# Re-timing the sample tokens' weighted value sums and their final layer norm in the shared event plan

A Trainium2 kernel in raw Bass, reviewed for correctness before it was run.

## The reference

~~~python
import math
import jax, jax.numpy as jnp
from jax import lax
import numpy as np
D_MODEL = 1024
BATCH = 1
SEQ = 512
DEPTH = 1
DEC_BATCH = 8
DEC_SEQ = 1
PAST_LEN = 4096
PAGE_SIZE = 128
PLE_DIM = 256
A_WIDTH = D_MODEL
A_GROUPS = 8
A_GROUP_DIM = A_WIDTH // A_GROUPS
A_CHUNK = 128
GLA_HEADS = 4
GLA_DK = D_MODEL // 2 // GLA_HEADS
GLA_DV = D_MODEL // GLA_HEADS
GLA_RANK = 16
GLA_TAU = 16.0
GLA_CHUNK = 16
PEER_HEADS = 8
PEER_NKEYS = 128
PEER_N = PEER_NKEYS * PEER_NKEYS
PEER_DKEY = 256
PEER_TOPK = 16
PEER_BLOCK = 128
DEEPNORM_ALPHA = (2.0 * DEPTH) ** 0.25
DEEPNORM_BETA = (8.0 * DEPTH) ** -0.25
LN_EPS = 1e-5
IN_SIZES = (A_WIDTH, A_WIDTH, GLA_HEADS * GLA_DK, GLA_HEADS * GLA_DK, GLA_HEADS * GLA_DV, GLA_HEADS * GLA_DV, GLA_RANK, D_MODEL, D_MODEL)
IN_COLS = sum(IN_SIZES)
kernel_name = 'hybrid_gmlp_gla_peer_decoder_step'
def _layernorm(x, g, b):
    xf = x.astype(jnp.float32)
    mu = jnp.mean(xf, axis=-1, keepdims=True)
    var = jnp.mean(jnp.square(xf - mu), axis=-1, keepdims=True)
    return ((xf - mu) * lax.rsqrt(var + LN_EPS) * g + b).astype(x.dtype)
def _chunk_spatial_gate(u, v, w_s, b_s):
    bsz, L, _ = v.shape
    c = min(L, A_CHUNK)
    n = L // c
    mask = jnp.tril(jnp.ones((c, c), dtype=bool))
    w = jnp.where(mask, w_s[:, :c, :c], 0)
    vc = v.reshape(bsz, n, c, A_GROUPS, A_GROUP_DIM)
    z = jnp.einsum('gts,bnsgd->bntgd', w, vc) + b_s[:, :c].T[:, :, None]
    return u * z.reshape(bsz, L, A_WIDTH)
def _gla_chunk(S, qkvg):
    q, k, v, g = qkvg
    c = q.shape[1]
    b = jnp.cumsum(g, axis=1)
    o_inter = jnp.einsum('bthk,bhkv->bthv', q * jnp.exp(b), S)
    mask = jnp.tril(jnp.ones((c, c), dtype=bool))[None, :, :, None, None]
    diff = b[:, :, None] - b[:, None, :]
    decay = jnp.where(mask, jnp.exp(jnp.minimum(diff, 0.0)), 0.0)
    att = jnp.einsum('bthk,bshk,btshk->bhts', q, k, decay)
    o = o_inter + jnp.einsum('bhts,bshv->bthv', att, v)
    b_last = b[:, -1]
    S_new = jnp.exp(b_last)[..., None] * S + jnp.einsum('bshk,bshv->bhkv', k * jnp.exp(b_last[:, None] - b), v)
    return S_new, o
def _gla(q, k, v, g, S0):
    bsz, L = q.shape[:2]
    c = math.gcd(L, GLA_CHUNK)
    n = L // c
    def to_chunks(t):
        return jnp.moveaxis(t.reshape(bsz, n, c, *t.shape[2:]), 1, 0)
    S_fin, o = lax.scan(_gla_chunk, S0, (to_chunks(q), to_chunks(k), to_chunks(v), to_chunks(g)))
    o = jnp.moveaxis(o, 0, 1).reshape(bsz, L, GLA_HEADS, GLA_DV)
    return o, S_fin
def _peer(x, w_q, keys, u_tab, v_tab):
    bsz, L, d = x.shape
    T = bsz * L
    blk = math.gcd(T, PEER_BLOCK)
    half = PEER_DKEY // 2
    keys_f = keys.astype(jnp.float32)
    def block(xb):
        q = (xb @ w_q).reshape(blk, PEER_HEADS, 2, half).astype(jnp.float32)
        mu = jnp.mean(q, axis=-1, keepdims=True)
        q = (q - mu) * lax.rsqrt(jnp.mean(jnp.square(q - mu), axis=-1, keepdims=True) + LN_EPS)
        s = jnp.einsum('thpd,hpnd->thpn', q, keys_f)
        s1, i1 = lax.top_k(s[:, :, 0], PEER_TOPK)
        s2, i2 = lax.top_k(s[:, :, 1], PEER_TOPK)
        cand = (s1[..., :, None] + s2[..., None, :]).reshape(blk, PEER_HEADS, PEER_TOPK * PEER_TOPK)
        sc, ci = lax.top_k(cand, PEER_TOPK)
        e1 = jnp.take_along_axis(i1, ci // PEER_TOPK, axis=-1)
        e2 = jnp.take_along_axis(i2, ci % PEER_TOPK, axis=-1)
        idx = e1 * PEER_NKEYS + e2
        gate = jax.nn.softmax(sc, axis=-1)
        h = jax.nn.gelu(jnp.einsum('thkd,td->thk', u_tab[idx], xb).astype(jnp.float32))
        w = (gate * h).astype(xb.dtype)
        return jnp.einsum('thk,thkd->td', w, v_tab[idx])
    y = lax.map(block, x.reshape(T // blk, blk, d))
    return y.reshape(bsz, L, d)
def _layer(x, p, S0, w_in, w_s, b_s, ln_v_g, ln_v_b, w_gk, b_gk, gla_norm_g, w_br_a, w_br_b, w_o,
           ln1_g, ln1_b, peer_wq, peer_keys, peer_u, peer_v, ln2_g, ln2_b, w_pe, w_pg):
    bsz, L, _ = x.shape
    proj = x @ w_in
    splits = np.cumsum(IN_SIZES)[:-1].tolist()
    ua, va, q, k, v, r, gk_low, g_a, g_b = jnp.split(proj, splits, axis=-1)
    va_n = _layernorm(jax.nn.gelu(va), ln_v_g, ln_v_b)
    y_a = _chunk_spatial_gate(jax.nn.gelu(ua), va_n, w_s, b_s)
    qf = q.reshape(bsz, L, GLA_HEADS, GLA_DK).astype(jnp.float32) * (GLA_DK ** -0.5)
    kf = k.reshape(bsz, L, GLA_HEADS, GLA_DK).astype(jnp.float32)
    vf = v.reshape(bsz, L, GLA_HEADS, GLA_DV).astype(jnp.float32)
    log_a = jax.nn.log_sigmoid((gk_low @ w_gk + b_gk).astype(jnp.float32)).reshape(bsz, L, GLA_HEADS, GLA_DK) / GLA_TAU
    o, S_new = _gla(qf, kf, vf, log_a, S0.astype(jnp.float32))
    o = o * lax.rsqrt(jnp.mean(jnp.square(o), axis=-1, keepdims=True) + LN_EPS) * gla_norm_g.astype(jnp.float32)
    y_b = jax.nn.silu(r) * o.reshape(bsz, L, GLA_HEADS * GLA_DV).astype(x.dtype)
    m = jax.nn.sigmoid(g_a) * (y_a @ w_br_a) + jax.nn.sigmoid(g_b) * (y_b @ w_br_b)
    x1 = _layernorm(DEEPNORM_ALPHA * x + m @ w_o, ln1_g, ln1_b)
    x2 = _layernorm(DEEPNORM_ALPHA * x1 + _peer(x1, peer_wq, peer_keys, peer_u, peer_v), ln2_g, ln2_b)
    x3 = x2 + (p @ w_pe) * jax.nn.sigmoid(x2 @ w_pg)
    c = min(L, A_CHUNK)
    return x3, S_new, va_n[:, L - c:]
def setup_inputs(seed: int = 0) -> dict:
    key = jax.random.key(seed)
    ks = jax.random.split(key, 32)
    def nrm(k, shape, scale):
        return jax.random.normal(k, shape, jnp.float32) * scale
    return {
        'x_prompt': nrm(ks[0], (BATCH, SEQ, D_MODEL), 1.0),
        'x_sample': nrm(ks[1], (DEC_BATCH, DEC_SEQ, D_MODEL), 1.0),
        'state_gla': nrm(ks[2], (DEPTH, DEC_BATCH, GLA_HEADS, GLA_DK, GLA_DV), 0.5),
        'p_prompt': nrm(ks[3], (DEPTH, BATCH, SEQ, PLE_DIM), 1.0),
        'p_sample': nrm(ks[4], (DEPTH, DEC_BATCH, DEC_SEQ, PLE_DIM), 1.0),
        'w_in': nrm(ks[5], (DEPTH, D_MODEL, IN_COLS), D_MODEL ** -0.5),
        'w_s': nrm(ks[6], (DEPTH, A_GROUPS, A_CHUNK, A_CHUNK), A_CHUNK ** -0.5),
        'b_s': 1.0 + nrm(ks[7], (DEPTH, A_GROUPS, A_CHUNK), 0.1),
        'ln_v_g': 1.0 + nrm(ks[8], (DEPTH, A_WIDTH), 0.05),
        'ln_v_b': nrm(ks[9], (DEPTH, A_WIDTH), 0.02),
        'w_gk': nrm(ks[10], (DEPTH, GLA_RANK, GLA_HEADS * GLA_DK), GLA_RANK ** -0.5),
        'b_gk': nrm(ks[11], (DEPTH, GLA_HEADS * GLA_DK), 0.1),
        'gla_norm_g': 1.0 + nrm(ks[12], (DEPTH, GLA_DV), 0.05),
        'w_br_a': nrm(ks[13], (DEPTH, A_WIDTH, D_MODEL), A_WIDTH ** -0.5),
        'w_br_b': nrm(ks[14], (DEPTH, GLA_HEADS * GLA_DV, D_MODEL), (GLA_HEADS * GLA_DV) ** -0.5),
        'w_o': nrm(ks[15], (DEPTH, D_MODEL, D_MODEL), DEEPNORM_BETA * D_MODEL ** -0.5),
        'ln1_g': 1.0 + nrm(ks[16], (DEPTH, D_MODEL), 0.05),
        'ln1_b': nrm(ks[17], (DEPTH, D_MODEL), 0.02),
        'peer_wq': nrm(ks[18], (DEPTH, D_MODEL, PEER_HEADS * PEER_DKEY), D_MODEL ** -0.5),
        'peer_keys': nrm(ks[19], (DEPTH, PEER_HEADS, 2, PEER_NKEYS, PEER_DKEY // 2), (PEER_DKEY // 2) ** -0.5),
        'peer_u': nrm(ks[20], (DEPTH, PEER_N, D_MODEL), D_MODEL ** -0.5),
        'peer_v': nrm(ks[21], (DEPTH, PEER_N, D_MODEL), DEEPNORM_BETA),
        'ln2_g': 1.0 + nrm(ks[22], (DEPTH, D_MODEL), 0.05),
        'ln2_b': nrm(ks[23], (DEPTH, D_MODEL), 0.02),
        'w_pe': nrm(ks[24], (DEPTH, PLE_DIM, D_MODEL), PLE_DIM ** -0.5),
        'w_pg': nrm(ks[25], (DEPTH, D_MODEL, D_MODEL), D_MODEL ** -0.5),
    }
def reference(x_prompt, x_sample, state_gla, p_prompt, p_sample, w_in, w_s, b_s, ln_v_g, ln_v_b, w_gk, b_gk,
              gla_norm_g, w_br_a, w_br_b, w_o, ln1_g, ln1_b, peer_wq, peer_keys, peer_u, peer_v, ln2_g, ln2_b,
              w_pe, w_pg):
    yp, ys = x_prompt, x_sample
    gla_p, gla_s, cv_p, cv_s = [], [], [], []
    for i in range(DEPTH):
        params = (w_in[i], w_s[i], b_s[i], ln_v_g[i], ln_v_b[i], w_gk[i], b_gk[i], gla_norm_g[i], w_br_a[i],
                  w_br_b[i], w_o[i], ln1_g[i], ln1_b[i], peer_wq[i], peer_keys[i], peer_u[i], peer_v[i],
                  ln2_g[i], ln2_b[i], w_pe[i], w_pg[i])
        s0_prompt = jnp.zeros((x_prompt.shape[0], GLA_HEADS, GLA_DK, GLA_DV), jnp.float32)
        yp, sp, vp = _layer(yp, p_prompt[i], s0_prompt, *params)
        ys, ss, vs = _layer(ys, p_sample[i], state_gla[i], *params)
        gla_p.append(sp)
        gla_s.append(ss)
        cv_p.append(vp)
        cv_s.append(vs)
    return (yp, ys, jnp.stack(gla_p), jnp.stack(gla_s), jnp.stack(cv_p), jnp.stack(cv_s))
_drawn_inputs = setup_inputs
def setup_inputs(seed=0):
    import zlib
    import numpy as np
    out = dict(_drawn_inputs(seed))
    spreads = {}
    factors = {'ln_v_b': 2.857, 'ln2_b': 3.224}
    for name, (base, spread) in spreads.items():
        noise = np.random.default_rng([zlib.crc32(name.encode()), seed]).standard_normal(out[name].shape)
        drawn = base * np.exp(spread * noise) if base else spread * noise
        out[name] = __import__('jax').numpy.asarray(drawn.astype(out[name].dtype))
    for name, factor in factors.items():
        out[name] = (out[name] * factor).astype(out[name].dtype)
    return out
~~~

## The kernel before

This version failed with a data race:

~~~text
RaceCondition: Single-core race (core 0)
READ(at31624_30_78) without proper synchronization with prior op WRITE(at31624_30_78) that updates v_in4 to 880, but this READ only waited on v_in4 >= 864. The prior op is SDMA packets on SWDGE queue 0 (qPoolDynamic) engines 0,1,2,3,4,5,6,7,8,9,10,11,12,13,14,15 (#913 on engine 0).
Prior Instruction I-4151 :  PL DMACopy out=[dt.float32@at31624_30_78_set:[[1024, 128], [1, 1024]]] in=[dt.float32@in_v_tab_set:[[1024, 16384], [1, 1024]], dt.uint32@idxV1_set+4:[[32, 128], [1, 1]], R[Pool_last_index_4149]] queue=qPoolDynamic mode=Copy oob_is_err=True cce_op=AluOpType.bypass single_packet=False ant_dge_precooked=False  update:S[v_in4]+=16
Current Instruction I-15096 :  PE Matmult wait:S[v_in7]>=864 out=[dt.float32@Y_set:[[1024, 32], [1, 512]]] in=[dt.float32@at31624_30_78_set:[[1024, 128], [1, 512]], dt.float32@at36744_35_83_set+96:[[1024, 128], [1, 32]]] start_tensor_calc=False stop_tensor_calc=False tile_size=(128, 32) tile_position=(0, 0) 
~~~

Parts that the change does not touch are left out, as marked.

~~~python
import math
from contextlib import ExitStack
import concourse.bass as bass
from concourse import mybir
F32 = mybir.dt.float32
U32 = mybir.dt.uint32
ALU = mybir.AluOpType
ACT = mybir.ActivationFunctionType
AX = mybir.AxisListType
D = 1024
T, S = 512, 8
N = T + S
NT = T // 128
KC = D // 128
G = 8
H, DK, DV, RANK = 4, 128, 256, 16
PH, NK, TOPK = 8, 128, 16
SLOTS = PH * TOPK
EPS = 1e-5
ALPHA = 2.0 ** 0.25
TAU = 16.0
NEG = -3.0e38
BC = 256
BLOCKS = [f"{name}{i}" for name, width in (("q", H * DK), ("k", H * DK), ("v", D), ("va", D), ("ua", D), ("r", D),
                                           ("ga", D), ("gb", D), ("bra", D), ("brb", D)) for i in range(width // BC)]
TILES = ((0, 1), (2, 3, NT))
NG = (256, 256 + S)
CW = 256 + S
RING = 3
ROUTE_PARTS = 7
AHEAD = 4
UB, VB = 6, 8
LAG = 4
PAIR = 2 * TOPK
ITERS = NT * PH
SAMPLE_ROUTES_AT = 21
SAMPLE_DOTS_AT, SAMPLE_SUMS_AT = 26, 28
REST_AT = {0: 18, 1: 20, 2: 27, NT: 30}
def group(j):
    return 0 if j < 2 else 1
def rows(j):
    return 128 if j < NT else S
def cols(j):
    return slice(128 * j, 128 * j + rows(j))
def local(j):
    return slice(128 * (j % 2), 128 * (j % 2) + 128) if j < NT else slice(256, CW)
def columns(g, name):
    return [("job", g, name, i, c) for i in range(2 if name in ("q", "k") else 4) for c in range(2)]
def natural(g, name, i):
    return [("job", g, name, i, j) for j in TILES[g]]
def weave(a, b):
    out, done = [], 0
    for i, e in enumerate(a):
        out.append(e)
        upto = (i + 1) * len(b) // len(a)
        out += b[done:upto]
        done = upto
    return out
def mixers(g):
    j0, j1 = TILES[g][:2]
    q = columns(g, "q")
    out = [("job", g, "low", 0)] + q[:2] + [("job", g, "decay", h) for h in range(H)] + [("soft", g)] + q[2:]
    out += [("scan", g)] + columns(g, "k")
    v = [natural(g, "v", i) for i in range(4)]
    out += v[0] + [("decays", j0)] + v[1] + [("decays", j1)] + v[2] + ([("decays", NT)] if g else []) + v[3]
    r = columns(g, "r")
    att, o, kv, ot = ({j: [("job", g, name, i, j) for i in range(2)] for j in TILES[g]} for name in ("att", "o", "kv", "ot"))
    out += [att[j0][0], r[0], o[j0][0], kv[j0][0], att[j0][1], r[1], r[2], o[j0][1], kv[j0][1], att[j1][0], r[3], r[4],
            o[j1][0], kv[j1][0], ("rms", j0), att[j1][1], r[5], r[6], o[j1][1], kv[j1][1], r[7], ("rms", j1)]
    gb = columns(g, "gb")
    gb = gb[4:] + gb[:4]
    if g:
        out += ot[j0] + ot[j1] + [("job", g, "sk", 0, NT)]
        for h in range(H):
            out += [("head", h)] + [("job", g, "outer", h, pair) for pair in range(4)] + [("job", g, "os", h, NT)]
            out += gb[2 * h:2 * h + 2]
        out += [("rms", NT)] + ot[NT]
    else:
        out += ot[j0] + gb[:1] + ot[j1] + gb[1:]
    out += columns(g, "brb")
    for i in range(3):
        out += natural(g, "va", i)
    out += natural(g, "va", 3)
    ua = columns(g, "ua")
    vln = [("vln", j, part) for j in TILES[g] for part in range(2)]
    out += weave(ua, vln)
    out += weave(columns(g, "ga"), [("job", g, "z", half, j) for j in TILES[g] for half in range(2)])
    out += columns(g, "bra")
    return out
def out_rows(g):
    return [("job", g, "wo", i, j) for i in range(4) for j in TILES[g]]
def queries(g):
    return [("job", g, "wq", i, j) for i in range(PH) for j in TILES[g]]
def cost(e):
    if e[0] == "job":
        return {"low": 1.5, "decay": 1.0, "wo": 3.8, "wq": 3.8, "att": 1.2, "o": 1.6, "kv": 1.0, "ot": 1.0, "z": 2.0,
                "outer": 1.4, "os": 3.2, "sk": 1.0, "t1": 1.0, "t2": 1.0}.get(e[2], 3.6)
    return 1.0
def spread_over(events, first, last):
    table, total, run = {}, sum(cost(e) for e in events), 0.0
    start = first[0] * TOPK + first[1]
    n = last[0] * TOPK + last[1] - start + 1
    for e in events:
        at = start + min(int(run / total * n), n - 1)
        table.setdefault(divmod(at, TOPK), []).append(e)
        run += cost(e)
    return table
def turn(g, name, j):
    return [("job", g, name, half, j) for half in range(2)]
def rest(j):
    return turn(1, "t2", j) + [("job", 1, w, s, j) for s in range(4) for w in ("pg", "pe")]
def choice(j, h):
    parts = [("route", j, h, part) for part in range(ROUTE_PARTS)]
    return parts[:2] + [("q turn", j, h), ("scores", j, h)] + parts[2:]
def choices_at():
    table = {}
    def put(events, step, slots):
        for e, k in zip(events, slots):
            table.setdefault(divmod(TOPK * step + k, TOPK), []).append(e)
    for r in range(1, ITERS):
        if r == 1:
            put(choice(0, 1), -1, (1, 2, 2, 3, 4, 5, 6, 7, 8))
        elif r == 2:
            put(choice(0, 2), -1, (9, 10, 11, 12, 13, 14, 16, 18, 20))
        elif r - 3 in range(SAMPLE_ROUTES_AT - 1, SAMPLE_ROUTES_AT + 2):
            put(choice(*divmod(r, PH)), r - 3, (8, 9, 10, 11, 12, 13, 14, 15, 15))
        elif r == 2 * PH:
            put(choice(*divmod(r, PH)), r - 3, (7, 9, 10, 11, 13, 15, 16, 18, 20))
        else:
            put(choice(*divmod(r, PH)), r - 3, (2, 4, 8, 9, 12, 14, 16, 18, 20))
    for half in range(2):
        put(choice(NT, half), SAMPLE_ROUTES_AT + half, (0, 1, 2, 3, 4, 5, 6, 7, 7))
    put([("samples",)], SAMPLE_ROUTES_AT + 1, (7,))
    return table
def plan():
    x1 = [[("x1", j, part) for part in range(2)] for j in range(NT + 1)]
    wo, wq = out_rows(0), queries(0)
    out = mixers(0) + wo[:7] + x1[0][:1] + wo[7:] + x1[0][1:] + turn(0, "t1", 0) + wq[:1]
    out += choice(0, 0)
    out += x1[1] + turn(0, "t1", 1) + wq[1:2]
    second = out_rows(1) + [e for j in TILES[1] for e in x1[j]]
    second += [e for j in TILES[1] for e in turn(1, "t1", j)]
    wq2 = queries(1)
    behind = spread_over(wq[2:] + mixers(1) + second + wq2[:1], (-1, 0), (13, 6))
    behind.update(spread_over(wq2[1:], (13, 10), (15, 15)))
    for j, at in REST_AT.items():
        for k, e in enumerate(rest(j)):
            behind.setdefault((at, k + 2), []).append(e)
            if e[2] == "pe":
                behind.setdefault((at, k + 4), []).append(("take", e))
    choices = choices_at()
    for n in range(-1, ITERS + 2):
        for k in range(TOPK if n <= ITERS else LAG):
            if n == SAMPLE_DOTS_AT and k % 2 == 0:
                out.append(("sample dot", k // 2))
            if n == SAMPLE_SUMS_AT and k == 0:
                out.append(("sample weights",))
            if n == SAMPLE_SUMS_AT and k in (3, 11):
                out += [("job", 1, "ssum", s, k // 8) for s in range(2)]
            if n == SAMPLE_SUMS_AT and k in (13, 15):
                out.append(("x2", NT, k // 2 - 6))
            if n + 1 < ITERS:
                out.append(("dots", n + 1, k))
            if PH < n < ITERS and n % PH == 1 and k in (5, 7):
                out.append(("x2", n // PH - 1, k // 2 - 2))
            if n in range(ITERS) and k == 1:
                out.append(("gelu", n))
            if n in range(ITERS) and k == 3:
                out.append(("weights", n))
                if n % 2:
                    out.append(("spread", n // 2))
            d = TOPK * (n - 1) + k - 3 - LAG
            if d % 4 == 0 and d in range(ITERS * TOPK):
                out.append(("sums", *divmod(d, TOPK)))
            b = (TOPK * (n - SAMPLE_DOTS_AT) + k + 1) // 2
            if k % 2 and b in range(S):
                out += [("job", 1, "row", b, s) for s in range(2)]
            out += choices.get((n, k), [])
            out += behind.get((n, k), [])
    out += [("x2", NT - 1, part) for part in range(2)] + rest(NT - 1)
    return out
PLAN = plan()
JOB = {e: n for n, e in enumerate(e for e in PLAN if e[0] == "job")}
ON_DVE = ("kv", "ot", "outer", "brb", "z", "bra", "wo", "pe", "row", "ssum")
ACT_DONE = {e: n + 1 for n, e in enumerate(e for e in JOB if e[2] not in ON_DVE)}
DVE_DONE = {e: n + 1 for n, e in enumerate(e for e in JOB if e[2] in ON_DVE)}
JOB_AT = list(JOB)
BANKS = 3
FIRST = 32 - S
def stream_of(g):
    order = [(name, 2 if name in ("q", "k") else 4) for name in ("q", "k", "v", "r", "gb", "brb", "va", "ua", "ga", "bra")]
    out = [(g, name, i) for name, n in order for i in ((2, 3, 0, 1) if name == "gb" else range(n))]
    out += [(g, "wo", i, half) for i in range(2) for half in range(2)]
    return out + [(g, "wq", i, half) for i in range(PH // 2) for half in range(2)]
STREAM = stream_of(0) + stream_of(1)
AT = {b: s for s, b in enumerate(STREAM)}
def last_job(b):
    return max(n for e, n in JOB.items() if e[1:3] == b[:2] and e[3] // (2 if b[1] in ("wo", "wq") else 1) == b[2])
def numbers(keys):
    return {k: n for n, k in enumerate(keys)}
ROUTE = numbers(e[1:3] for e in PLAN if e[0] == "route" and e[3] == 0)
LN = numbers(e[:2] for e in PLAN if e[0] in ("vln", "x1", "x2") and e[2] == 0)
X2 = numbers(e[1] for e in PLAN if e[0] == "x2" and e[2] == 0)
REST = numbers(e[4] for e in PLAN if e[0] == "job" and e[2:4] == ("pe", 3))
PT_IN = {j: sum(16 if i == NT else 128 for i in list(REST)[:REST[j] + 1]) for j in REST}
U_SAMPLE, V_SAMPLE = (SAMPLE_DOTS_AT + 1) * TOPK, (SAMPLE_SUMS_AT - 1) * TOPK
def u_number(n, k):
    before = k // 2 + 1 if n == SAMPLE_DOTS_AT + 1 else S if n > SAMPLE_DOTS_AT else 0
    return n * TOPK + k + before
def u_sample(b):
    return U_SAMPLE + 3 * b
def v_number(n, k):
    before = 4 * (1 + k // 8) if n == SAMPLE_SUMS_AT - 1 else S if n >= SAMPLE_SUMS_AT else 0
    return n * TOPK + k + before
def v_sample(b):
    return V_SAMPLE + b % 4 + 12 * (b // 4)
def tokens_of(k):
    return 8 * (k % 4) + k // 4
def decoder_step(nc, x_all, x_t, state, p_t, w_blk, w_gkl, w_gk, b_gk, ws_t, ws0, b_s, lnv_g, lnv_b, gn_g,
                 w_o, ln1_g, ln1_b, w_q, keys_t, u_tab, v_tab, ln2_g, ln2_b, w_pe, w_pg,
                 y_all, st_p, st_s, cv_p, cv_s):
    with ExitStack() as ctx:
        def sem(name):
            return ctx.enter_context(nc.semaphore(name))
        def tensor(name, shape, dt=F32):
            return ctx.enter_context(nc.sbuf_tensor(name, shape, dt))
        WORDS = 51944
        base = -(-nc.sbuf_base // 32) * 32
        tensor("arena", [128, WORDS])
        assert nc.sbuf_base == base + 4 * WORDS, (nc.sbuf_base, base)
        placed = []
        def at(off, *shape, dtype=F32):
            n = math.prod(shape)
            assert off + n <= WORDS, (off, n)
            placed.append(off)
            t = nc.alloc_sbuf_tensor_at(f"at{off}_{len(placed)}", [128, *shape], dtype, offset=base + 4 * off)
            return t[(slice(None),) * (1 + len(shape))]
        place = [0]
        def room(n):
            place[0] += n
            return place[0] - n
        def take(*shape):
            return at(room(math.prod(shape)), *shape)
        TW = KC * CW
        O_RING = room(RING * 2048)
        ring = [at(O_RING + 2048 * i, KC, BC) for i in range(RING)]
        ring_wide = [at(O_RING + 2048 * i, KC // 2, 512) for i in range(RING)]
        keysT = take(2 * PH, NK)
        O_X1 = room((NT + 1) * D)
        x1 = at(O_X1, NT + 1, D)
        O_LNA = room(2 * D)
        lna_g, lna_b = at(O_LNA, D), at(O_LNA + D, D)
        qS = at(O_LNA, 2, 256)
        ln2g, ln2b = take(D), take(D)
        wsT = take(G, 128)
        Sst = take(H, DV)
        gkl, wgk = take(CW)[0:RANK], take(H * DK)[0:RANK]
        gl = take(KC, RANK)
        bsrow = take(G * 128)[0:1]
        ubuf = [take(D) for _ in range(UB)]
        vbuf = [take(D) for _ in range(VB)]
        wpadV = [take(PAIR, 32) for _ in range(2)]
        Q = [take(PH, 256) for _ in range(2)]
        onehot = take(2, TOPK, TOPK)
        scores = onehot.rearrange("p a b c -> p (a b c)")[:, 0:2 * NK].rearrange("p (a b) -> p a b", a=2)
        cand = onehot.rearrange("p a b c -> p (a b c)")[:, 2 * NK:2 * NK + TOPK * TOPK]
        qT = take(2, 128)
        O_X, O_QK, O_R = room(TW), room(TW), room(TW)
        xT, qkT, rT = (at(o, KC, CW) for o in (O_X, O_QK, O_R))
        gbT, x1T, uaT = qkT, qkT, rT
        O_L = room(2592)
        logT, gaT = at(O_L, H, CW), at(O_L, KC, CW)
        Ep, Em = at(O_L + H * CW, H, 128), at(O_L + H * CW + 512, H, 128)
        o_at = O_L + H * CW
        oN = [at(o_at, H, DV), at(O_X1 + 2 * D, H, DV)]
        attS, knat = at(o_at + 1024, 2, 128), at(o_at + 1280, 2, 128)
        knatS = at(o_at + 1024, H, 128)[0:S]
        kpad = at(O_L, S, 128)[0:S]
        S0 = at(O_X1 + 2 * D, S, DV)
        mask, ones = take(128), take(128)
        aP = take(128)
        assert place[0] == WORDS, place[0]
        wpg = [at(O_RING, KC, 512), at(O_QK, KC, 512)]
        sg, pT = at(O_RING + 4096, D), at(O_RING + 5120, 2, 128)
        wpe = at(O_X, 2, D)
        x2T = at(O_L, KC, 128)
        idxS, gatesS = at(O_L + 1024, 2, TOPK, dtype=U32), at(O_L + 1056, 2, TOPK)
        idxT, gateT = at(O_L + 1088, PAIR, dtype=U32), at(O_L + 1120, PAIR)
        wpad = at(O_L + 1280, S, S)
        hS, aS = (at(O_L + 1344 + S * i, S) for i in range(2))
        hS2 = at(O_L + 1376, 2, S)
        def values(j):
            return x1[:, 2 + j % 2, :] if j < NT else x1[:, NT, :]
        def q_of(j, h):
            return Q[j % 2][:, h, :] if j < NT else qS[:, h, :]
        ident = tensor("ident", [128, 128])
        idx = tensor("idx", [128, AHEAD, TOPK], U32)
        gates = tensor("gates", [128, AHEAD, TOPK])
        wgt, wT = tensor("wgt", [128, 2, PAIR]), tensor("wT", [128, 2, PAIR])
        idxV = [tensor(f"idxV{i}", [128, PAIR], U32) for i in range(4)]
        vals, e12 = (tensor(n, [128, 2, TOPK]) for n in ("vals", "e12"))
        abf = vals
        inds, abu = (tensor(n, [128, 2, TOPK], U32) for n in ("inds", "abu"))
        indf = tensor("indf", [128, 2, TOPK])
        top, ex, iota16 = (tensor(n, [128, TOPK]) for n in ("top", "ex", "iota16"))
        topi = tensor("topi", [128, TOPK], U32)
        iotau = tensor("iotau", [128, TOPK], U32)
        hraw, hact = (tensor(n, [128, 2, TOPK]) for n in ("hraw", "hact"))
        bnR, mvR = tensor("bnR", [128, 2, 6]), tensor("mvR", [128, 2, 2])
        sdR, rsR = tensor("sdR", [128, 2]), tensor("rsR", [128, 2])
        bn, mv = ([tensor(f"{n}{i}", [128, *shape]) for i in range(2)] for n, shape in (("bn", (2, 6)), ("mv", (2,))))
        sd, rs = ([tensor(f"{n}{i}", [128, 1]) for i in range(2)] for n in ("sd", "rs"))
        ss, sdO = tensor("ss", [128, 2, H]), tensor("sdO", [128, H])
        soft = tensor("soft", [128, 3])
        bgk, gng = tensor("bgk", [128, H]), tensor("gng", [128, 2])
        mid = tensor("mid", [128, NT, 2, H])
        fac = tensor("fac", [128, NT + 1, H])
        egT = tensor("egT", [128, H, S])
        w00 = tensor("w00", [S, G])
        dg, bs0 = tensor("dg", [S, G, S]), tensor("bs0", [1, G, S])
        qpad = tensor("qpad", [128, S, S])
        Y = ctx.enter_context(nc.psum_tensor("Y", [128, 2, 512], F32))
        PJ = ctx.enter_context(nc.psum_tensor("PJ", [128, BANKS, 512], F32))
        R = ctx.enter_context(nc.psum_tensor("R", [128, 512], F32))
        XD = ctx.enter_context(nc.psum_tensor("XD", [128, 1024], F32))
        x_in = [sem(f"x_in{i}") for i in range(KC // 2)]
        x2_in, gl_in, small_in, row_in, ws_in = (sem(n) for n in ("x2_in", "gl_in", "small_in", "row_in", "ws_in"))
        blk_in = [sem(f"blk_in{i}") for i in range(RING)]
        lnv_in, ln1_in, ln2_in, keys_in = (sem(n) for n in ("lnv_in", "ln1_in", "ln2_in", "keys_in"))
        xr_in = [sem(f"xr_in{j}") for j in range(NT + 1)]
        wpg_in, wpe_in, pt_in = sem("wpg_in"), sem("wpe_in"), sem("pt_in")
        s0_in, s0_out = sem("s0_in"), sem("s0_out")
        const_ok, cst_v, pool_chain, act_chain, dve_chain = (sem(n) for n in (
            "const_ok", "cst_v", "pool_chain", "act_chain", "dve_chain"))
        pj_done, pj_act, pj_dve = sem("pj_done"), sem("pj_act"), sem("pj_dve")
        soft_part, mid_ok, fac_ok, ent_ok, e_ok, qk_ok = (sem(n) for n in (
            "soft_part", "mid_ok", "fac_ok", "ent_ok", "e_ok", "qk_ok"))
        att_ok, s_ok, ms_ok, sdo_ok, on_ok, kpad_ok, s0_new = (sem(n) for n in (
            "att_ok", "s_ok", "ms_ok", "sdo_ok", "on_ok", "kpad_ok", "s0_new"))
        var_ok, sd_ok, vn_ok, m_ok, x1_ok, x2_ok = (sem(n) for n in ("var_ok", "sd_ok", "vn_ok", "m_ok", "x1_ok", "x2_ok"))
        varr_ok, sdr_ok, nmr_ok, qn_ok, qt_done, qt_ok, s_done, sc_ok, exp_in, exp_ok, route_ok, idxv_ok = (sem(n) for n in (
            "varr_ok", "sdr_ok", "nmr_ok", "qn_ok", "qt_done", "qt_ok", "s_done", "sc_ok", "exp_in", "exp_ok", "route_ok", "idxv_ok"))
        u_in = [sem(f"u_in{i}") for i in range(UB)]
        v_in = [sem(f"v_in{i}") for i in range(VB)]
        u_used, v_used, h_ok, g_ok, w_ok, wpv_ok, ap_ok, y_done, y_read = (sem(n) for n in (
            "u_used", "v_used", "h_ok", "g_ok", "w_ok", "wpv_ok", "ap_ok", "y_done", "y_read"))
        hs_ok, gs_ok, wpad_ok, ids_ok = (sem(n) for n in ("hs_ok", "gs_ok", "wpad_ok", "ids_ok"))
        x3_ok, cv_out, stp_out, y_out = (sem(n) for n in ("x3_ok", "cv_out", "stp_out", "y_out"))
        block = ctx.enter_context(nc.Block())
        @block.sync
        def _(sp):
            def load_block(s):
                b = STREAM[s]
                if s >= RING:
                    sp.wait_ge(pj_done, last_job(STREAM[s - RING]) + 1)
                if b[1] == "wo":
                    sp.dma_start(ring_wide[s % RING], w_o[b[2]][:, 4 * b[3]:4 * b[3] + 4, :]).then_inc(blk_in[s % RING], 16)
                elif b[1] == "wq":
                    sp.dma_start(ring_wide[s % RING], w_q[b[2]][:, 4 * b[3]:4 * b[3] + 4, :]).then_inc(blk_in[s % RING], 16)
                else:
                    sp.dma_start(ring[s % RING], w_blk[BLOCKS.index(f"{b[1]}{b[2]}")]).then_inc(blk_in[s % RING], 16)
# ... lines 362 to 393 left out
            for s, b in enumerate(STREAM):
                both.setdefault(last_job(b), []).append(s)
            rest_order = list(REST)
            for e in PLAN:
                if e[0] == "job":
# ... lines 399 to 429 left out
                    if e[2:4] == ("pe", 3):
# ... lines 431 to 438 left out
                        else:
                            natural_order = y_all[cols(j), :].rearrange("(j c i) d -> c j i d", j=4, c=4)
                            for c in range(4):
                                sp.dma_start(natural_order[c], x1[32 * c:32 * c + 32, j, :]).then_inc(y_out, 16)
                elif e[0] == "vln" and e[2] == 1:
                    j = e[1]
                    if j >= 3:
# ... lines 446 to 459 left out
        def _(pool):
# ... lines 461 to 481 left out
            for n in range(-1, ITERS + 2):
# ... lines 483 to 486 left out
                for k in range(TOPK if n <= ITERS else LAG):
                    if n == SAMPLE_DOTS_AT and k % 2 == 0:
                        gather_u(u_sample(k // 2), idxT[:, FIRST + k // 2:FIRST + k // 2 + 1])
                    if n + 1 < ITERS:
# ... lines 491 to 494 left out
                    if i == 0:
                        pool.wait_ge(idxv_ok, m // 2 + 1)
                    if m == SAMPLE_SUMS_AT - 1 and i % 8 == 0:
                        for b in range(i // 2, i // 2 + 4):
                            gather_v(v_sample(b), idxT[:, FIRST + b:FIRST + b + 1])
# ... lines 500 to 502 left out
        def _(act):
# ... lines 504 to 508 left out
            def evacuate(e):
# ... lines 510 to 533 left out
                elif name == "va":
                    p = rows(c)
                    if g and i == 0:
                        act.wait_ge(s0_out, 16 * H)
                    act.activation(values(c)[0:p, BC * i:BC * i + BC], src[0:p, 0:BC], ACT.Gelu_apprx_tanh).then_inc(pj_act, 1)
# ... lines 539 to 633 left out
            for e in PLAN:
# ... lines 635 to 642 left out
                elif what == "rms":
# ... lines 644 to 646 left out
                    act.activation(sdO[0:p, :], ss[0:p, j % 2, :], ACT.Sqrt).then_inc(sdo_ok, 1)
                elif what in ("vln", "x1", "x2") and args[1] == 0:
                    p, i = rows(args[0]), int(what == "x2")
                    act.wait_ge(var_ok, LN[what, args[0]] + 1)
                    act.activation(sd[i][0:p, :], mv[i][0:p, 1:2], ACT.Sqrt).then_inc(sd_ok, 1)
# ... lines 652 to 661 left out
                elif what == "spread":
                    spread(*args)
                elif what == "sample dot" and args[0] == S - 1:
                    act.wait_ge(hs_ok, 1)
                    act.activation(aS, hS, ACT.Gelu_apprx_tanh).then_inc(gs_ok, 1)
        @block.vector
        def _(v):
# ... lines 669 to 743 left out
            def layernorm(what, j, part):
                p, i = rows(j), int(what == "x2")
                t = values(j)[0:p] if what == "vln" else x1[0:p, j, :]
                if part == 0:
# ... lines 748 to 751 left out
                    elif j == NT:
                        v.wait_ge(pj_dve, DVE_DONE["job", 1, "ssum", 1, 1])
                    else:
                        v.wait_ge(y_done, j + 1)
# ... lines 756 to 762 left out
                loaded, n, gain, shift, done = {
                    "vln": (lnv_in, 32 * (group(j) + 1), lna_g, lna_b, vn_ok),
                    "x1": (ln1_in, 32 * (group(j) + 1), lna_g, lna_b, x1_ok),
                    "x2": (ln2_in, 32, ln2g, ln2b, x2_ok)}[what]
                v.wait_ge(sd_ok, LN[what, j] + 1)
                link(v.reciprocal(rs[i][0:p, :], sd[i][0:p, :]))
# ... lines 769 to 773 left out
            def combine(e):
# ... lines 775 to 825 left out
                if name == "row":
# ... lines 827 to 836 left out
                    return
                if name == "ssum":
                    t = x1[0:S, NT, 512 * i:512 * i + 512]
                    if c:
                        v.wait_ge(pj_dve, DVE_DONE["job", 1, "ssum", i, 0])
                    v.scalar_tensor_tensor(out=t, in0=t, scalar=1.0 if c else ALPHA, in1=src[0:S, :], op0=ALU.mult,
                                           op1=ALU.add).then_inc(pj_dve, 1)
# ... lines 844 to 873 left out
            def route(j, h, part):
# ... lines 875 to 912 left out
                else:
# ... lines 914 to 920 left out
                    v.sem_inc(route_ok, 1)
                    if j < NT and h % 2:
                        pair = (j * PH + h) // 2
                        if pair >= 4:
# ... lines 925 to 927 left out
            def dot(n, k):
                m = u_number(n, k)
                if n % PH == 0 and k == 0:
                    v.wait_ge(x1_ok, n // PH + 1)
                    link(v.tensor_copy(XD[:, :], x1[:, n // PH, :]))
# ... lines 933 to 947 left out
            for e in PLAN:
                what, args = e[0], e[1:]
                if what == "job":
                    if e in DVE_DONE and e[2] not in ("row", "pe"):
                        combine(e)
                    if e[2] == "att":
# ... lines 954 to 966 left out
                elif what == "head":
                    sample_head(*args)
                elif what in ("vln", "x1", "x2"):
                    layernorm(*e)
                elif what == "route":
# ... lines 972 to 989 left out
        def _(pe):
# ... lines 991 to 995 left out
            def job(e):
# ... lines 997 to 1004 left out
                if name == "low":
# ... lines 1006 to 1008 left out
                    for k in range(KC):
                        if g == 0 and k % 2 == 0:
                            pe.wait_ge(x_in[k // 2], 16)
                        last = mm(out[0:RANK, 0:ng], gl[:, k, :], xT[:, k, 0:ng], start=k == 0, stop=k == KC - 1)
# ... lines 1013 to 1115 left out
                elif name == "row":
                    pe.wait_ge(x1_ok, NT + 1)
                    last = mm(out, ident[0:S, i:i + 1].broadcast_to([S, 128]), x1[0:S, NT, 512 * c:512 * c + 512], start=True,
                              stop=True)
                elif name == "ssum":
                    pe.wait_ge(wpad_ok, 1)
                    for b in range(4 * c, 4 * c + 4):
# ... lines 1123 to 1136 left out
                last.then_inc(pj_done, 1)
                if name == "ssum" and i:
                    pe.wait_ge(pj_done, n + 1)
                    pe.sem_inc(v_used, 4)
# ... lines 1141 to 1197 left out
def kernel(**inputs):
# ... lines 1199 to 1209 left out
    for name in BLOCKS:
# ... lines 1211 to 1215 left out
        else:
            src, c = w_in, starts[kind] + BC * i
        blocks.append(chunked(src[:, c:c + BC], BC)[0])
    x_all = np.concatenate([a["x_prompt"][0], a["x_sample"][:, 0]])
    p_all = np.concatenate([a["p_prompt"][0, 0], a["p_sample"][0, :, 0]])
# ... lines 1221 to 1246 left out
    for name, t in ins.items():
        arrays[f"in_{name}"] = np.ascontiguousarray(t)
        aps.append(nc.dram_tensor(f"in_{name}", t.shape, F32, kind="ExternalInput").ap())
    for name, shape in outs.items():
        aps.append(nc.dram_tensor(f"out_{name}", shape, F32, kind="ExternalOutput").ap())
# ... lines 1252 to 1259 left out
~~~

## The change

The eight sample tokens borrow slots of the `vbuf` ring, and the tensor engine must release ring slots in the order in which Pool fills them. The change places the four `ssum` jobs at steps 6, 7, 14 and 15 of iteration 28. Each group of four sample rows is then consumed after the prompt sums that precede it in gather order and before those that follow it. The sample tile's second layer norm moves to iteration 29, after all its sums and still ahead of its `rest` jobs at iteration 30.

~~~diff
--- before.py
+++ after.py
@@ -154,12 +154,12 @@
             if n == SAMPLE_DOTS_AT and k % 2 == 0:
                 out.append(("sample dot", k // 2))
             if n == SAMPLE_SUMS_AT and k == 0:
                 out.append(("sample weights",))
-            if n == SAMPLE_SUMS_AT and k in (3, 11):
-                out += [("job", 1, "ssum", s, k // 8) for s in range(2)]
-            if n == SAMPLE_SUMS_AT and k in (13, 15):
-                out.append(("x2", NT, k // 2 - 6))
+            if n == SAMPLE_SUMS_AT and k in (6, 7, 14, 15):
+                out.append(("job", 1, "ssum", k % 2, k // 8))
+            if n == SAMPLE_SUMS_AT + 1 and k in (5, 7):
+                out.append(("x2", NT, k // 2 - 2))
             if n + 1 < ITERS:
                 out.append(("dots", n + 1, k))
             if PH < n < ITERS and n % PH == 1 and k in (5, 7):
                 out.append(("x2", n // PH - 1, k // 2 - 2))
~~~

## The check

The check is the build for the chip, then a run in the instruction-level simulator with its race detector on. The run must end, and the outputs must be finite and agree with the reference within bounds. The ways it can end:

A. it passes
B. a data race: two accesses to the same memory (SBUF, PSUM or DRAM) that nothing orders, a PSUM bank conflict among them
C. a semaphore race: a wait that different increments can meet, or an increment or clear that is not ordered with a wait and can change what the wait sees
D. deadlock or hang: instructions wait on each other for ever, whether the build finds the cycle, the simulator stops, or the run times out
E. NaN or inf turns up in an output or on the way
F. wrong values: finite, but they differ from the reference by more than the check allows
G. a read of memory that was never written or still holds another tile's data, or an access out of bounds
H. the build refuses the kernel: no space, an operand or instruction that the hardware rules do not allow, or a check of the builder such as low-precision accumulation
I. the chip stops the program with an error

## The review, before the run

**Why the old version raced.** The ring has `VB = 8` slots, and `v_used` is one running count over all of them. A release is only meaningful if PE consumes in gather-number order.
- `v_sample` gives b 0–3 the numbers 432–435 and b 4–7 the numbers 444–447.
- `v_number(27, 0..7)` is 436–443, and `v_number(27, 8..15)` is 448–455.
- `sums` runs at d = 16(n-1)+k-7, so (26,12), which uses 428–431, falls at n=28, k=3.
- The old plan put both `ssum(·,0)` jobs at k=3 ahead of that event. Their `sem_inc(v_used, 4)` therefore released 428–431 before those rows were read. Gather 436 then overwrote slot 4, which matches the report (`v_in4` to 880 against 864).

**New PE order at n=28.** `ssum` is appended earlier in the loop body than `sums`.

| Step | Event | Numbers | `v_used` after |
|---|---|---|---|
| k=3 | sums(26,12) | 428–431 | 432 |
| k=6, 7 | ssum(0,0), ssum(1,0) | 432–435 | 436 |
| k=7 | sums(27,0) | 436–439 | 440 |
| k=11 | sums(27,4) | 440–443 | 444 |
| k=14, 15 | ssum(0,1), ssum(1,1) | 444–447 | 448 |
| k=15 | sums(27,8) | 448–451 | 452 |

This is exactly gather order. `("job", 1, "ssum", k % 2, k // 8)` yields (0,0), (1,0), (0,1), (1,1). The release sits under `if name == "ssum" and i:`, so it follows the second half. `pe.wait_ge(pj_done, n + 1)` ensures both halves have finished reading.

**Deadlock.** The Pool offset is not shown. Taking it as 16(n-1)+k-4, which the `LAG` term suggests, the tight gathers are these:
- Gather 436 at (28,4) needs 428, released by the sums at (28,3).
- Gather 440 at (28,8) needs 432, released by ssum(1,0) at (28,7).
- Gathers 444–447 at (28,12) need 436–439, released at (28,7).
- Gather 448 at (28,12) needs 440, released at (28,11).
- Gather 452 at (29,0) needs 444, released by ssum(1,1) at (28,15).

Each release depends only on PE work whose own gathers were issued earlier. PE needs no dot product from the same step to get there. No cycle appears.

**PSUM banks.** Job order is unchanged, so the rotation over `BANKS = 3` is unchanged. ssum(0,0), (1,0), (0,1) and (1,1) reuse the banks of pe2, pg3, pe3 and ssum(0,0). `pe` jobs are evacuated late through `take`, so a DVE job between the two would misnumber `pj_dve`. Tile 2's `pe` jobs are at (27,5..11) and their takes at (27,7..13), all before n=28. The sample tile's are in n=30. Safe.

**Accumulation into `x1[0:S, NT]`.** The c=1 half waits on `DVE_DONE["job", 1, "ssum", i, 0]`. `ALPHA` is applied only when c=0. The `row` jobs that read this tile end at n=26. Safe.

**Sample layer norm.** At n=29, k=5 and 7, `k // 2 - 2` gives parts 0 and 1. Part 0 waits on `DVE_DONE["job", 1, "ssum", 1, 1]`, which is now in the preceding iteration. The order of `x2` stays 0, 1, 2, NT, 3, and `LN`, `X2` and `REST` are derived from the plan. 29 % 8 = 5, so no prompt `x2` shares the iteration. `rest(NT)` starts at (30,2). Safe.

**Semaphore counts.** `v_used` is incremented only by PE. The explicit `sem_inc` waits for its matmul, so earlier matmul increments have landed. The `v_in` thresholds follow number // 8, and a slot cannot be refilled before release. `wpad` at `O_L + 1280` lies clear of `x2T`, which ends at `O_L + 1024`.

**Shapes and numerics.** No operand, dtype or address changes, and the four-row groupings are the same.

**Least trust.** The previous run stopped at n=28, so the sample `rest`, the last tile and the final comparison have not been exercised in that run. The closing `rest(NT - 1)` adds `pe` jobs with no `take` event. Their evacuation must be in the DVE lines not shown, and the change does not touch it.

Chances: A 0.80, B 0.07, C 0.02, D 0.04, E 0.01, F 0.04, G 0.01, H 0.01, I 0.00.

Forecast: A

## The result

The version deadlocked.

~~~text
DeadlockException: Deadlock detected!
simulate(): machine quiescent with 5 timeline(s) still parked — deadlock:
  core 0 I-15500: parked on SemWait { wait: SyncWait { sync_type: semaphore, id: 133, ant_name: Some("pj_dve"), wait_mode: sem_ge_imm, wait_value: Some(133), wait_reg: None }, receive_overhead_ns: 12 }
  core 0 I-15540: parked on SemWait { wait: SyncWait { sync_type: semaphore, id: 97, ant_name: Some("barrier_Pool_Activation_PE_DVE_SP_release"), wait_mode: sem_ge_imm, wait_value: Some(1), wait_reg: None }, receive_overhead_ns: 11 }
  core 0 I-15544: parked on SemWait { wait: SyncWait { sync_type: semaphore, id: 96, ant_name: Some("barrier_Pool_Activation_PE_DVE_SP_gather"), wait_mode: sem_ge_imm, wait_value: Some(4), wait_reg: None }, receive_overhead_ns: 8 }
  core 0 I-430: parked on SemWait { wait: SyncWait { sync_type: semaphore, id: 192, ant_name: Some("x3_ok"), wait_mode: sem_ge_imm, wait_value: Some(20), wait_reg: None }, receive_overhead_ns: 0 }
  core 0 I-5893: parked on SemWait { wait: SyncWait { sync_type: semaphore, id: 131, ant_name: Some("pj_done"), wait_mode: sem_ge_imm, wait_value: Some(364), wait_reg: None }, receive_overhead_ns: 4 }
  Core 0: PE is stuck at I-15500 (EventSemaphore, just before kernel.py:1041): pj_dve (Sem133) is 132 and must be >= 133. Everything found on this core that adds to it has run; DVE I-10358 (TensorTensor, kernel.py:865) is the last in program order.
  Core 0: SP is stuck at I-430 (DMACopy, kernel.py:442): x3_ok (Sem192) is 16 and must be >= 20. Everything found on this core that adds to it has run; DVE I-10360 (TensorTensor, kernel.py:867) is the last in program order.
  Core 0: DVE is stuck at I-15540 (EventSemaphore, just after kernel.py:772): barrier_Pool_Activation_PE_DVE_SP_release (Sem97) is 0 and must be >= 1. PL I-15545 (EventSemaphore) would add 4, but comes 1 instruction after I-15544, where PL is stuck.
  Core 0: ACT is stuck at I-5893 (EventSemaphore, just before kernel.py:566): pj_done (Sem131) is 363 and must be >= 364. PE I-15508 (Matmult, kernel.py:1041) would add 1, but comes 8 instructions after I-15500, where PE is stuck; 3 more instructions would add to it.
  Core 0: PL is stuck at I-15544 (EventSemaphore, just after kernel.py:480): barrier_Pool_Activation_PE_DVE_SP_gather (Sem96) is 1 and must be >= 4. ACT I-15535 (Drain, just after kernel.py:566) would add 1, but comes 5 instructions after I-5893, where ACT is stuck; 2 more instructions would add to it.
~~~

## The repair

A later version passed the same check. Against the failing version:

~~~diff
--- before.py
+++ after.py
@@ -171,19 +171,20 @@
                     out.append(("spread", n // 2))
             d = TOPK * (n - 1) + k - 3 - LAG
             if d % 4 == 0 and d in range(ITERS * TOPK):
                 out.append(("sums", *divmod(d, TOPK)))
             b = (TOPK * (n - SAMPLE_DOTS_AT) + k + 1) // 2
             if k % 2 and b in range(S):
                 out += [("job", 1, "row", b, s) for s in range(2)]
             out += choices.get((n, k), [])
             out += behind.get((n, k), [])
-    out += [("x2", NT - 1, part) for part in range(2)] + rest(NT - 1)
+    out += [("x2", NT - 1, part) for part in range(2)]
+    out += [x for e in rest(NT - 1) for x in ((e, ("take", e)) if e[2] == "pe" else (e,))]
     return out
 PLAN = plan()
 JOB = {e: n for n, e in enumerate(e for e in PLAN if e[0] == "job")}
 ON_DVE = ("kv", "ot", "outer", "brb", "z", "bra", "wo", "pe", "row", "ssum")
 ACT_DONE = {e: n + 1 for n, e in enumerate(e for e in JOB if e[2] not in ON_DVE)}
 DVE_DONE = {e: n + 1 for n, e in enumerate(e for e in JOB if e[2] in ON_DVE)}
 JOB_AT = list(JOB)
 BANKS = 3
 FIRST = 32 - S
~~~

## Why

**The fault.** The tail of the plan creates four `pe` jobs and never asks the vector engine to empty them. The line is `out += [("x2", NT - 1, part) for part in range(2)] + rest(NT - 1)`. `rest(j)` yields two `t2` jobs, then `pg` and `pe` for s = 0 to 3.

The DVE loop does not take a `pe` job when it meets the job itself: `if e in DVE_DONE and e[2] not in ("row", "pe"):` guards `combine(e)`. For the tiles in `REST_AT`, the plan adds a separate event, `behind.setdefault((at, k + 4), []).append(("take", e))`. `REST_AT` has the keys 0, 1, 2 and NT. Tile 3, which is NT - 1, gets its jobs from the tail, with no `take`.

**The arithmetic.** The `ON_DVE` jobs number kv 8, ot 10, outer 16, brb 16, z 10, bra 16, wo 20, pe 20, row 16 and ssum 4, which makes 136. Tile 3's `pe` jobs come last, so `DVE_DONE` gives them 133 to 136. The other engine's jobs number 231, so there are 367 in all. The last ten are indices 357 to 366: t2, t2, pg0, pe0, pg1, pe1, pg2, pe2, pg3, pe3.

With `BANKS = 3`, pe0 (360), pg1 (361) and pe1 (362) reuse the banks of 357, 358 and 359, which ACT evacuates. Job 363, pg2, reuses the bank of job 360, pe0. That needs `pj_dve` at 133.

**Order, then who waits.** In plan order, DVE runs both parts of `x2` for tile 3, passes the remaining entries without work, and reaches the closing barrier. The tool places it there, just after line 772. PE comes to pg2 and waits: "pj_dve (Sem133) is 132 and must be >= 133", and "Everything found on this core that adds to it has run".

PE waits for an increment that DVE's program does not contain, so no cycle is needed. The other engines follow from this:
- ACT waits for `pj_done` at 364, which is job 363 finishing.
- SP waits for `x3_ok` at 20. It stands at 16, four for each of four tiles.
- Pool and DVE wait at the barrier for the rest.

**The edit under review.** The same tail stood in the earlier version, whose run stopped at the `v_in4` race. The move of `ssum` and the sample `x2` did not cause this deadlock. The tool reports no race this time, the engines reach the closing jobs, and the repaired version passes with those lines untouched. The move therefore removed the race and exposed a fault that already stood behind it.

**The repair.** The comprehension `for x in ((e, ("take", e)) if e[2] == "pe" else (e,))` puts a `take` after each of tile 3's four `pe` jobs. DVE then empties them, `pj_dve` can reach 136 and `x3_ok` can reach 20. This is a cure: the missing work is done. Lowering the waits instead would have left tile 3's embedding term out of the result. Splitting off the `x2` half of the old line changes nothing.

**Not settled.** The DVE branch for `take` and PE's bank wait are in lines left out. That the wait is the one for pg2 rests on the counts, which agree with `pj_done` at 363 and four increments outstanding.

## On a chip

The fault would hang a chip too: by the code and the tool message, PE waits on a semaphore count that no instruction in the program supplies, and tile 3's rows are not stored in full. The Trainium skill, "Debugging Trainium Hangs", lists unsatisfiable semaphore waits among the causes of kernel hangs; no hardware run is shown.

## The review in hindsight

The review reached the right place and let it go: "The closing `rest(NT - 1)` adds `pe` jobs with no `take` event. Their evacuation must be in the DVE lines not shown, and the change does not touch it." It listed the line under least trust, but it assumed that some other branch empties those jobs and leaned on the change not touching it.

The DVE lines left out could not be read, but the visible lines already spoke against such a branch. The guard excludes `"pe"` from the ordinary path, and the plan pairs 16 of the 20 `pe` jobs with a `take`. Counting 136 DVE jobs against the three-bank rotation would have put the stop at pg2 of tile 3.

The review also noted that the earlier run stopped at iteration 28, so that run had not shown the tail to work. That called for more than 0.04 on D.

Its analysis of the edit itself holds. Its count of gather numbers and releases explains the old race, and the new order in its `v_used` table removed it.

## What to carry to other kernels

A run that stops early says nothing about the code after the stop. When a change fixes the first failure, review the rest of the program as if it were new, closing steps after the loop included.

Where each job needs a second event to consume it, count jobs and consuming events over the whole plan. Check especially the instances that are emitted outside the common loop. A wait can hang with no cycle at all, simply because the increment it counts on was never issued.
